# A change to a kernel

A Trainium2 kernel in Tile. Each change is traced through the code before it is run; then its result is given, and at the end why.

## The inputs

From the reference program:

~~~python
D_MODEL = 1024
BATCH = 1
SEQ = 1024
DEPTH = 1
CHUNK = 64
P_DIM = 256
SB_HEAD_DIM = 64
SB_WIDTH = 3 * D_MODEL // 8
SB_HEADS = SB_WIDTH // SB_HEAD_DIM
SB_QBLOCK = 128
ML_HEADS = 4
ML_WIDTH = 3 * D_MODEL // 8
ML_HEAD_DIM = ML_WIDTH // ML_HEADS
CONV_K = 4
SGU_WIDTH = D_MODEL - SB_WIDTH - ML_WIDTH
SGU_GROUPS = 4
SGU_GROUP_DIM = SGU_WIDTH // SGU_GROUPS
SGU_BLOCK = 128
IN_SPLITS = (SB_WIDTH, SB_WIDTH, SB_WIDTH, ML_WIDTH, ML_WIDTH, ML_WIDTH, ML_WIDTH, ML_HEADS, ML_HEADS, SGU_WIDTH, SGU_WIDTH)
N_IN = 3 * SB_WIDTH + 4 * ML_WIDTH + 2 * ML_HEADS + 2 * SGU_WIDTH
N_GROUPS = 4
EXPERTS_PER_GROUP = 8
N_EXPERTS = N_GROUPS * EXPERTS_PER_GROUP
TOP_K = 2
D_EXPERT = D_MODEL // 4
MOE_BLOCK = 512
EPS = 1e-6
kernel_name = "hymba_style_sb_mlstm_gmlp_hmoe_ple"
F32 = jnp.float32
~~~

The reference program's inputs, by name, type and shape:

~~~text
x: float32 [1, 1024, 1024]
p: float32 [1, 1, 1024, 256]
norm1_g: float32 [1, 1024]
w_in: float32 [1, 1024, 3208]
conv_w: float32 [1, 4, 768]
conv_b: float32 [1, 768]
igate_b: float32 [1, 4]
fgate_b: float32 [1, 4]
mnorm_g: float32 [1, 384]
sb_out_g: float32 [1, 384]
sgu_ln_g: float32 [1, 256]
sgu_ln_b: float32 [1, 256]
sgu_w: float32 [1, 4, 128, 128]
sgu_b: float32 [1, 4, 128]
sgu_out_g: float32 [1, 256]
w_out: float32 [1, 1024, 1024]
norm2_g: float32 [1, 1024]
router_gw: float32 [1, 1024, 4]
router_gb: float32 [1, 4]
router_ew: float32 [1, 1024, 32]
router_eb: float32 [1, 32]
w_gate: float32 [1, 32, 1024, 256]
w_up: float32 [1, 32, 1024, 256]
w_down: float32 [1, 32, 256, 1024]
ple_norm_g: float32 [1, 1024]
ple_gate_w: float32 [1, 1024, 1024]
ple_proj_w: float32 [1, 256, 1024]
final_g: float32 [1024]
~~~

## The kernel

This version passes the check below. Parts that the changes do not touch are left out, as marked.

~~~python
import math
from contextlib import ExitStack
import concourse.bass as bass
import concourse.tile as tile
from concourse import mybir
from concourse.bass import ds
from concourse.masks import make_identity
from concourse._compat import with_exitstack
F32 = mybir.dt.float32
F16 = mybir.dt.float16
I32 = mybir.dt.int32
AF = mybir.ActivationFunctionType
OP = mybir.AluOpType
# ... lines 14 to 16 left out
P = 128
S = 1024
D = 1024
NT = S // P
# ... lines 21 to 35 left out
NE = 32
EPG = 8
DE = 256
# ... lines 39 to 54 left out
def hybrid_kernel(ctx, tc, x, p, norm1_g, w_in, conv_w, conv_b, igate_b, fgate_b, mnorm_g, sb_out_g,
# ... lines 56 to 60 left out
    def pool(c, name, bufs=1, side="left", space=None):
# ... lines 62 to 65 left out
    ps = pool(ctx, "ps", 1, space=PSUM)
# ... lines 67 to 69 left out
    def bank(which, name, dt=F32, n=512):
        i = turn.get(which, 0)
        turn[which] = i + 1
        b = which[i % len(which)]
        return ps.tile([P, n], dt, tag="b" + b, name=name)
# ... lines 75 to 79 left out
    def rsq(ms, n, cnt, name, tag):
        a = small.tile([P, n], F32, name=name + "a", tag=tag + "a")
        nc.vector.tensor_scalar(a, ms, 1.0 / cnt, EPS, op0=OP.mult, op1=OP.add)
# ... lines 83 to 89 left out
    def split(hi, lo, src, scale):
        nc.scalar.activation(hi, src, AF.Copy, scale=scale)
        nc.vector.scalar_tensor_tensor(lo, src, scale, hi, op0=OP.mult, op1=OP.subtract)
    def mm3(o, a, w, first, last):
        nc.tensor.matmul(o, a[0], w[0], start=first, stop=False)
# ... lines 95 to 105 left out
    nc.gpsimd.affine_select(negm, negm, pattern=[[-1, P]], compare_op=OP.is_gt, fill=-60000.0,
                            base=0, channel_multiplier=1)
    wmask = const.tile([P, P], F32, name="wmask")
    nc.vector.memset(wmask, 0.0)
    nc.gpsimd.affine_select(wmask, wmask, pattern=[[1, P]], compare_op=OP.is_ge, fill=-1e30,
                            base=0, channel_multiplier=-1)
    tri = const.tile([P, P], F16, name="tri")
    nc.vector.memset(tri, 1.0)
    nc.gpsimd.affine_select(tri, tri, pattern=[[1, P]], compare_op=OP.is_gt, fill=0.0,
                            base=0, channel_multiplier=-1)
# ... lines 116 to 122 left out
    zqk = dram.tile([2 * WM, S], F32, name="zqk")
    zvb = dram.tile([S, HM * (DM + 1)], F32, name="zvb")
    zob = dram.tile([S, WM], F32, name="zob")
    zyc = dram.tile([S, WU], F32, name="zyc")
    mxd = dram.tile([NT * HM, P], F32, name="mxd")
    dcd = dram.tile([NT * HM, 1], F32, name="dcd")
    hn2s = dram.tile([S, 2 * D], F16, name="hn2s")
    h2s = dram.tile([S, D], F32, name="h2s")
    pps = dram.tile([S, D], F32, name="pps")
    tab = dram.tile([S * NE, 4], I32, name="tab")
    ys = dram.tile([2 * S, D], F32, name="ys")
    arena = pool(ctx, "arena").tile([P, 36 * S], F16, name="arena")
# ... lines 135 to 147 left out
        def tile(self, shape, dt, tag, name=None, bufs=None):
            offs = self.tags[tag]
            self.n[tag] += 1
            return view(offs[(self.n[tag] - 1) % len(offs)], shape, dt)
    hTh = view(0, [P, KT, S], F16)
    hTl = view(16384, [P, KT, S], F16)
# ... lines 154 to 156 left out
    def awake(n, which="7"):
        pz = bank(which, f"awake{n}")
# ... lines 159 to 179 left out
    def split_w(W):
        def lo(h, l, st):
            nc.vector.scalar_tensor_tensor(l, st, SW, h, op0=OP.mult, op1=OP.subtract)
            W[3]()
        for n in range(KT // 2):
            if n:
                lo(*W[2][n - 1])
# ... lines 187 to 189 left out
        lo(*W[2][-1])
    def proj(name, m, n, ops, halves=True):
        pz = bank("012", name)
# ... lines 193 to 217 left out
    at = pool(cA, "at", 2, "right")
# ... lines 219 to 243 left out
    def qk_tiles(j):
        if j % 2:
            return [wol[:, 2 * n:2 * n + 2] for n in range(3)]
        return [qkp.tile([P, 2, S], F16, name=f"{n}{j}", tag=n) for n in ("QH", "QL", "KS")]
    QKS = [qk_tiles(0)]
    with ExitStack() as cx:
# ... lines 250 to 261 left out
        def turned(t):
            sl = slice(t * P, t * P + P)
            pts = []
            for k0 in (0, 4):
                pt = bank("56", f"pt{t}{k0}")
# ... lines 267 to 281 left out
        def others_turned():
            pv = bank("56", "pvec")
            nc.tensor.transpose(pv[:, :64], vrow, ident[:64, :64])
            nc.vector.tensor_copy(vec, pv[:, :64])
            pt = bank("56", "psw")
# ... lines 287 to 346 left out
    def sgu(i):
# ... lines 348 to 360 left out
        nc.gpsimd.tensor_tensor(vf, vf, lgb[:, 1], op=OP.add)
        yield
        yield
        pm = bank("012", f"pm{i}")
# ... lines 365 to 368 left out
        for g in range(NG):
            gs = slice(g * 64, g * 64 + 64)
            nc.vector.scalar_tensor_tensor(yc[:, gs], pm[:, gs], vec[:, 46 + g:47 + g], u[:, gs],
                                           op0=OP.add, op1=OP.mult)
# ... lines 373 to 389 left out
        live = []
# ... lines 391 to 425 left out
    def conv_out(pz, jj, half):
        if half == 0:
            cxs[jj] = ev.tile([P, S + 3], F32, name=f"cx{jj}", tag="cx")
# ... lines 429 to 434 left out
        ca = ev.tile([P, S], F32, name=f"ca{jj}", tag="ca", bufs=3)
        cw = lambda tp: vec[:, 16 + 6 * tp + jj:17 + 6 * tp + jj]
        nc.vector.tensor_scalar(ca, cx_[:, 3:], cw(3), vec[:, 40 + jj:41 + jj], op0=OP.mult, op1=OP.add)
        nc.vector.scalar_tensor_tensor(ca, cx_[:, 2:2 + S], cw(2), ca, op0=OP.mult, op1=OP.add)
        yield
        for tp in (1, 0):
            nc.vector.scalar_tensor_tensor(ca, cx_[:, tp:tp + S], cw(tp), ca, op0=OP.mult, op1=OP.add)
        sg = ev.tile([P, S], F32, name=f"cs{jj}", tag="ca", bufs=3)
# ... lines 443 to 455 left out
    def gate_rows():
# ... lines 457 to 466 left out
        pt = bank("012", "grt")
# ... lines 468 to 470 left out
        nc.vector.tensor_scalar(li, pt[:R, 0:P], gb[:, 0:1], None, op0=OP.add)
        nc.vector.tensor_scalar(lf, pt[:R, P:2 * P], gb[:, 1:2], None, op0=OP.add)
# ... lines 473 to 479 left out
        nc.vector.tensor_tensor_scan(m0, lf, li, -1e30, op0=OP.add, op1=OP.max)
        nc.vector.tensor_tensor_scan(ga, one1[:R].to_broadcast([R, P]), lf, 0.0, op0=OP.mult, op1=OP.add)
        yield
        pt = bank("012", "gre")
# ... lines 484 to 486 left out
        be = mi[:, HM + R:2 * R + HM]
        nc.vector.tensor_copy(be, pt[0:1, 0:R])
        for h in range(HM):
            nc.vector.tensor_tensor_scan(mi[:, HM + h:HM + R:HM], be[:, h::HM], pt[0:1, R + h:2 * R:HM], 0.0,
                                         op0=OP.add, op1=OP.max)
        yield
        pt = bank("012", "grm")
# ... lines 494 to 496 left out
        nc.vector.scalar_tensor_tensor(m0, ga, gb[:, 3:4], m0, op0=OP.add, op1=OP.max)
# ... lines 498 to 506 left out
        pt = bank("012", "grc")
        for n, e in enumerate((li, e1, e2, e3)):
# ... lines 509 to 517 left out
        live = [fetch(0), fetch(1)]
# ... lines 519 to 523 left out
    class Step:
        def __init__(self, h, i):
            self.h, self.i, self.n = h, i, (i + 1) * P
        def scores(self):
# ... lines 528 to 531 left out
            for s0 in range(0, n, 512):
                m = min(512, n - s0)
                pz = bank("34", f"z{h}{i}{s0}")
# ... lines 535 to 540 left out
        def clamp(self):
            self.w = 512 if self.n <= 512 else S
            self.zc = at.tile([P, self.w], F32, name=f"zc{self.h}{self.i}", tag=f"zc{self.w}")
            for s0, m, pz in self.z:
                nc.vector.tensor_scalar(self.zc[:, s0:s0 + m], pz[:, :m], 0.125, ZCLAMP, op0=OP.mult, op1=OP.min)
        def softplus(self):
            self.sp = at.tile([P, self.w], F32, name=f"sp{self.h}{self.i}", tag=f"sp{self.w}", bufs=1)
            nc.scalar.activation(self.sp[:, :self.n], self.zc[:, :self.n], AF.Exp)
            nc.scalar.activation(self.sp[:, :self.n], self.sp[:, :self.n], AF.Ln, bias=one1)
        def sums(self):
            n, sp = self.n, self.sp[:, :self.n]
            nc.vector.tensor_tensor_scan(sp[:, ::-1], one1.to_broadcast([P, n]), sp[:, ::-1],
                                         0.0, op0=OP.mult, op1=OP.add)
# ... lines 554 to 556 left out
        def turned(self):
            h, i = self.h, self.i
            self.t = []
            for s0 in range(0, i + 1, 4):
                m = min(4, i + 1 - s0)
                pt = bank("56", f"at{h}{i}{s0}")
# ... lines 563 to 565 left out
        def high(self):
            self.a = []
            for s, (m, pt) in enumerate(self.t):
                ah = at.tile([P, 512], F16, name=f"ah{self.h}{self.i}{s}", tag="ah", bufs=3)
                nc.scalar.activation(ah[:, :m * P], pt[:, :m * P], AF.Copy)
                self.a.append(ah)
        def low(self):
            for s, (m, pt) in enumerate(self.t):
                al = at.tile([P, 512], F16, name=f"al{self.h}{self.i}{s}", tag="al", bufs=3)
                nc.vector.tensor_tensor(al[:, :m * P], pt[:, :m * P], self.a[s][:, :m * P], op=OP.subtract)
                self.a[s] = [(self.a[s][:, b * P:(b + 1) * P], al[:, b * P:(b + 1) * P]) for b in range(m)]
        def values(self):
            self.pa = bank("7", f"av{self.h}{self.i}")[:, :P].rearrange("p (l d) -> p l d", l=2)
            for sb, (ah, al) in enumerate(sum(self.a, [])):
# ... lines 580 to 582 left out
        def finish(self):
            h, i = self.h, self.i
            nc.vector.tensor_reduce(ya[:, i, h * DA:(h + 1) * DA], self.pa.rearrange("p l d -> p d l"),
                                    axis=AX.X, op=OP.add)
# ... lines 587 to 596 left out
    class Rows:
        def __init__(self, c):
            self.c, self.sl, self.early = c, slice(c * P, c * P + P), c < 2
        def tile(self, shape, tag, bufs=1):
            if self.early:
                return wp.tile(shape, F32, tag)
            return m3.tile(shape, F32, name=f"{tag}{self.c}", tag=tag, bufs=bufs)
        def bank(self, which, name):
            return bank("012" if self.early else which, name)
# ... lines 606 to 636 left out
        def decay(self):
            for h in range(HM):
                nc.vector.scalar_tensor_tensor(self.WT[:, h], self.WT[:, h], COLS[:, 0, self.c, h:h + 1], wmask,
                                               op0=OP.add, op1=OP.min)
            nc.scalar.activation(self.WT, self.WT, AF.Exp)
        def scores(self):
            c, qk = self.c, self.qk
            pS = self.bank("2", f"pS{c}")
            for h in range(HM):
                nc.tensor.matmul(pS[:, h * P:(h + 1) * P], qk[:, HM + h], qk[:, h], start=True, stop=True)
            if c < NT - 1:
                pk = self.bank("3", f"pkt{c}")
# ... lines 649 to 657 left out
        def reads(self):
            c = self.c
            pn = self.bank("4", f"pn{c}")
# ... lines 661 to 663 left out
            if c:
                pi = self.bank("5", f"pi{c}")
# ... lines 666 to 668 left out
                nc.vector.tensor_tensor(nd, nd, v97(pn), op=OP.add)
# ... lines 670 to 682 left out
        def state(self):
# ... lines 684 to 686 left out
            pc = self.bank("3", f"pcs{c}")
# ... lines 688 to 692 left out
            else:
                for h in range(HM):
                    nc.vector.scalar_tensor_tensor(Cst[:, h], Cst[:, h], DC[:, c, h:h + 1], pc[:DM, h * 97:(h + 1) * 97],
                                                   op0=OP.mult, op1=OP.add)
# ... lines 697 to 704 left out
        def turned(self):
# ... lines 706 to 708 left out
            for a, y in enumerate((ya[:, t], self.yb)):
                pt = bank("67", f"yt{t}{a}")
# ... lines 711 to 714 left out
            for a, pt in enumerate(pts):
                split(self.yT[:, 0, 4 * a:4 * a + 4], self.yT[:, 1, 4 * a:4 * a + 4], pt, 1.0)
        def out_mm(self, nh, j0=0, j1=KT):
            ns = slice(nh * 512, nh * 512 + 512)
            if j0 == 0:
                self.po = bank("01", f"po{self.c}{nh}")
            for j, k in list(enumerate(KMAP))[j0:j1]:
                mm3(self.po, (self.yT[:, 0, j], self.yT[:, 1, j]), (woh[:, k, ns], wol[:, k, ns]), j == 0, j == KT - 1)
        def residual(self, nh):
            t = self.c
            if nh == 0:
                self.h2 = o3.tile([P, D], F32, name=f"h2{t}", tag="h2")
            ns = slice(nh * 512, nh * 512 + 512)
            nc.vector.scalar_tensor_tensor(self.h2[:, ns], self.po, ISW, self.xt[:, ns], op0=OP.mult, op1=OP.add)
            if nh:
                if t < NT - 1:
                    nc.sync.dma_start(h2s[self.sl, :], self.h2)
                tap("h2", lambda d: d[self.sl, :], self.h2)
                self.r = rnorm(self.h2, D, f"ro{t}", "no")
        def normed(self):
            t = self.c
            nc.vector.scalar_tensor_tensor(self.xt, self.h2, self.r, g2, op0=OP.mult, op1=OP.mult)
            self.hl = o2.tile([P, 2, D], F16, name=f"hl{t}", tag="hl")
            nc.scalar.activation(self.hl[:, 0], self.xt, AF.Copy)
            eng = nc.vector if t == NT - 1 else nc.gpsimd
            eng.tensor_tensor(self.hl[:, 1], self.xt, self.hl[:, 0], op=OP.subtract)
            eng = nc.gpsimd if t == NT - 1 else nc.sync
            eng.dma_start(hn2s[self.sl, :], self.hl.rearrange("p a n -> p (a n)"))
        def hidden(self):
            t = self.c
            self.hT = o2.tile([P, 2, KT, P], F16, name=f"h2T{t}", tag="h2T", bufs=1)
            for a in range(2):
                pt = bank("67", f"h2t{t}{a}", F16, 1024)
                for k in range(KT):
                    nc.tensor.transpose(pt[:, k * P:(k + 1) * P], self.hl[:, a, k * P:(k + 1) * P], identh)
                (nc.vector.tensor_copy if a and t < NT - 1 else nc.scalar.copy)(self.hT[:, a], pt.rearrange("p (k t) -> p k t", t=P))
        def logits(self):
            t = self.c
            pr = self.pr = bank("5", f"pr{t}")[:, :72].rearrange("p (a n) -> p a n", a=2)
            for k in range(KT):
                nc.tensor.matmul(pr.rearrange("p a n -> p (a n)"), self.hT[:, 0, k], wr[:, k].rearrange("p a n -> p (a n)"),
                                 start=(k == 0), stop=False)
                nc.tensor.matmul(pr[:, 0, :], self.hT[:, 1, k], wr[:, k, 0], start=False, stop=(k == KT - 1))
        def route(self):
            t = self.c
            ls = small.tile([P, 36], F32, name=f"ls{t}", tag="ls")
            nc.vector.tensor_reduce(ls, self.pr.rearrange("p a n -> p n a"), axis=AX.X, op=OP.add)
            lt = small.tile([P, 36], F32, name=f"lt{t}", tag="lt")
            nc.vector.scalar_tensor_tensor(lt, ls, ISW, rb, op0=OP.mult, op1=OP.add)
            tap("lg", lambda d: d[self.sl, :], lt)
            sm = self.sm = lambda n, name, dt=F32: small.tile([P, n], dt, name=f"{name}{t}", tag=name)
            gl, el = lt[:, 0:4], lt[:, 4:36]
            gm = sm(1, "gm")
            nc.vector.tensor_reduce(gm, gl, axis=AX.X, op=OP.max)
            eq = sm(4, "eq")
            nc.vector.scalar_tensor_tensor(eq, gl, gm, wi, op0=OP.is_equal, op1=OP.mult)
            top = sm(1, "top")
            nc.vector.tensor_reduce(top, eq, axis=AX.X, op=OP.max)
            nc.vector.tensor_scalar(eq, eq, top, -1e30, op0=OP.is_lt, op1=OP.mult)
            em = sm(NE, "em")
            nc.vector.tensor_tensor(em.rearrange("p (g e) -> p g e", e=EPG), el.rearrange("p (g e) -> p g e", e=EPG),
                                    eq.unsqueeze(2).to_broadcast([P, 4, EPG]), op=OP.add)
            mx = sm(8, "mx")
            nc.vector.max(mx, em)
            ix = sm(8, "ix", mybir.dt.uint32)
            nc.vector.max_index(ix, mx, em)
            xf = sm(2, "xf")
            nc.vector.tensor_copy(xf, ix[:, 0:2])
            self.M = [sm(NE, "M1"), sm(NE, "M2")]
            for k in range(2):
                nc.vector.tensor_scalar(self.M[k], ei, xf[:, k:k + 1], None, op0=OP.is_equal)
            self.Mh = sm(NE, "Mh", F16)
            nc.vector.tensor_tensor(self.Mh, self.M[0], self.M[1], op=OP.add)
            self.top, self.lt, self.gm = mx, lt, gm
        def weights(self):
            t, sm, mx = self.c, self.sm, self.top
            gx = sm(4, "gx")
            nc.vector.tensor_scalar(gx, self.lt[:, 0:4], self.gm, None, op0=OP.subtract)
            gs = sm(1, "gs")
            nc.scalar.activation(gx, gx, AF.Exp, accum_out=gs)
            dx = sm(1, "dx")
            nc.vector.tensor_tensor(dx, mx[:, 1:2], mx[:, 0:1], op=OP.subtract)
            nc.scalar.activation(dx, dx, AF.Exp)
            dn = sm(1, "den")
            nc.vector.scalar_tensor_tensor(dn, dx, 1.0, gs, op0=OP.add, op1=OP.mult)
            nc.vector.reciprocal(dn, dn)
            nc.vector.tensor_scalar(vf32[:, t, 0, 2:3], dn, ISW, None, op0=OP.mult)
# ... lines 802 to 814 stand in the diff
            sf = sm(2, "sf")
# ... lines 816 to 833 stand in the diff
            si = self.sm(2, "si", I32)
            for k in range(2):
                nc.gpsimd.tensor_copy(si[:, k:k + 1], self.sf[:, k:k + 1])
                s_ = nc.gpsimd.indirect_dma_start(
                    out=tab, out_offset=bass.IndirectOffsetOnAxis(ap=si[:, k:k + 1], axis=0),
                    in_=vals[:, t, k, :], in_offset=None)
                for o in sc:
                    tc.declare_no_dep(s_.ins, o.ins, reason="distinct rows")
                sc.append(s_)
    def projections():
        jobs = (("wu0", [(CUC, WU)], lambda W: proj_uv(0, W)),
                ("wu1", [(CUC + WU, WU)], lambda W: proj_uv(1, W)),
                ("w1", [(CQA + P, P), (CKA + P, P)], lambda W: proj_qk(1, W, QKS[1], 0, 1)),
                ("wc0", [(CQB, WM)], lambda W: proj_conv(0, W)),
                ("w2", [(CQA + 2 * P, P), (CKA + 2 * P, P)], lambda W: proj_qk(2, W, QKS[2], 0, 1)),
                ("wob", [(COB, WM + 8)], proj_ob),
                ("wc1", [(CKB, WM)], lambda W: proj_conv(1, W)),
                ("wvb", [(CVB, WM)], proj_vb))
        W = load_w(*jobs[0][:2])
        for _ in split_w(W):
            pass
        nxt, sp = None, []
        def run(groups, first, name):
            for g, (mms, then) in enumerate(groups):
                for pz in mms:
                    if pz is not None:
                        fresh.append(then(pz))
                    yield
                if g == first:
                    sp.append(split_w(nxt))
                    side.append(sp[0])
            for g in sp:
                for _ in g:
                    pass
                state[name] = 1
            sp.clear()
        for n, job in enumerate(jobs):
            if job[0] in ("w1", "w2"):
                QKS.append(qk_tiles(int(job[0][1])))
            groups = job[2](W)
            nxt = load_w(*jobs[n + 1][:2]) if n + 1 < len(jobs) else None
            yield from run(groups, 0 if nxt else -1, nxt and jobs[n + 1][0])
            W = nxt
    KMAP = (0, 1, 2, 6, 3, 4, 5, 7)
    T = [Rows(c) for c in range(NT)]
    with tc.manual_schedule(engines=FOUR):
        todo = projections()
        NJ, NS, NSLOT = 88, HA * NT, 56
        steps = [Step(h, i) for h in range(HA) for i in (0, 7, 1, 6, 2, 5, 3, 4)]
        done = 0
        def stage(s, *fns):
            if 0 <= s < NS:
                for f in fns:
                    getattr(steps[s], f)()
        m2, wo = None, w_out_all()
        for s in range(NSLOT + 2):
            if state["sgu"] and state["wvb"]:
                if wo is not None:
                    side.append(wo)
                    wo = None
            if m2 is None and state["conv"] == 6 and state["gates"] and state["vb"] > 1:
                cU.close()
                cL.close()
                cM = ExitStack()
                m2 = pool(cM, "m2", 2)
                for t in range(2):
                    T[t].load_m()
                    T[t].load_y()
                DC = m2.tile([DM, NT, HM], F32, name="DC", bufs=1)
                Cst = m2.tile([DM, HM, DM + 1], F32, name="Cst", bufs=1)
                nc.sync.dma_start(DC, bass.AP(tensor=dcd.tensor, offset=dcd.offset, ap=[[0, DM], [1, HM * NT]])
                                  .rearrange("p (s h) -> p s h", h=HM))
                first = s
            if m2 is not None and s - first in (1, 3):
                side.append(T[(s - first) // 2].chunk())
            for g in fresh:
                if next(g, side) is not side:
                    side.append(g)
            fresh.clear()
            advance(quick)
            stage(s - 7, "finish")
            stage(s - 1, "clamp")
            stage(s - 5, "high")
            stage(s - 3, "weights")
            stage(s - 1, "softplus")
            stage(s - 2, "sums")
            stage(s - 5, "low")
            advance()
            want = min(NJ, NJ * (s + 1) // NSLOT)
            if done < want:
                next(todo)
                done += 1
            stage(s - 6, "values")
            while done < want:
                next(todo)
                done += 1
            stage(s - 4, "turned")
            stage(s, "scores")
            advance(quick)
            if DEBUG:
                print(s, done, state, m2 is not None, wo is None)
        while side:
            advance()
    cA.close()
    for t in T:
        t.early = False
    ready = [view(o, [P, 2 * D], F32) for o in (0, 8192, 16384, 24576, 32768)]
    gpool = Slots(gh=(40960, 49152), gl=(57344, 65536))
    m3 = pool(cM, "m3", 1)
    cO = ExitStack()
    o2 = pool(cO, "o2", 2, "right")
    lo = pool(cO, "lo", 1, "right")
    o3 = pool(cO, "o3", 2, "right")
    g2 = lo.tile([P, D], F32, name="g2")
    wr = lo.tile([P, KT, 2, 36], F16, name="wr")
    rb = lo.tile([P, 36], F32, name="rb")
    T[0].load_x()
    T[1].load_x()
    nc.gpsimd.dma_start(g2, rows(norm2_g, D))
    wrs = view(65536, [P, KT, 36], F32)
    nc.sync.dma_start(wrs[:, :, 0:4], router_gw[0].rearrange("(k q) n -> q k n", q=P))
    nc.sync.dma_start(wrs[:, :, 4:36], router_ew[0].rearrange("(k q) n -> q k n", q=P))
    split(wr[:, :, 0], wr[:, :, 1], wrs, SW)
    nc.gpsimd.dma_start(rb[:, 0:4], rows(router_gb, 4))
    nc.gpsimd.dma_start(rb[:, 4:36], rows(router_eb, 32))
    fill = view(69632, [P, NE * S // P // 4, 4], I32)
    nc.gpsimd.memset(fill, 0)
    nc.gpsimd.memset(fill[:, :, 0:2], BIG)
    for a in range(4):
        nc.gpsimd.dma_start(tab.rearrange("(a q r) c -> a q r c", q=P, a=4)[a], fill)
    wi = lo.tile([P, 4], F32, name="wi")
    nc.gpsimd.iota(wi, pattern=[[-1, 4]], base=4, channel_multiplier=0, allow_small_or_imprecise_dtypes=True)
    ei = lo.tile([P, NE], F32, name="ei")
    nc.gpsimd.iota(ei, pattern=[[1, NE]], base=0, channel_multiplier=0, allow_small_or_imprecise_dtypes=True)
    vals = const.tile([P, NT, 2, 4], I32, name="vals")
    for k in range(2):
        nc.gpsimd.iota(vals[:, :, k, 0], pattern=[[P, NT]], base=0, channel_multiplier=1)
# ... lines 971 to 979 stand in the diff
    nc.gpsimd.iota(tok, pattern=[[P, NT]], base=0, channel_multiplier=1, allow_small_or_imprecise_dtypes=True)
    first = const.tile([P, 2], I32, name="first")
    Macc = const.tile([P, NE], F16, name="Macc")
    nc.vector.memset(Macc, 0.0)
    sc = []
    ysc = []
    class Expert:
        def __init__(self, e, w, g, wx=None, tb=None, xg=None):
            self.e, self.w, self.g, self.wx, self.tb, self.xg = e, w, g, wx, tb, xg
            self.st, self.slot = [None] * 3, [None] * 3
            self.ids = first[:, e:e + 1] if e in (0, 1) else None
        def fetch(self, slot, a, q=nc.sync):
            self.slot[a] = slot
            self.st[a] = slot.rearrange("p (k n) -> p k n", k=KT if a < 2 else 2)
            q.dma_start(self.st[a], self.w[a].rearrange("(k q) n -> q k n", q=P))
        def free(self, a, now=True):
            if now and self.e != "o":
                ready.append(self.slot[a])
        def split_g(self, a, half=None):
            if a == 0 and not half:
                self.gw = [self.g.tile([P, KT, 2 * DE], F16, name=f"g{p_}{self.e}", tag=f"g{p_}") for p_ in "hl"]
            cs = slice(a * DE, (a + 1) * DE)
            ks = slice(0, KT) if half is None else slice(half * 4, half * 4 + 4)
            split(self.gw[0][:, ks, cs], self.gw[1][:, ks, cs], self.st[a][:, ks], SW)
            self.free(a, half != 0)
        def split_d(self):
            if self.e == "o":
                self.dw = [xg.rearrange("p a k n -> p (a k n)").rearrange("p (k n) -> p k n", k=2) for xg in xgs[1:3]]
            elif self.e == 0:
                self.dw = [yaf[:, a * D:(a + 1) * D].bitcast(F16).rearrange("p (k n) -> p k n", k=2) for a in range(2)]
            else:
                self.dw = [self.wx.tile([P, 2, D], F16, name=f"d{p_}{self.e}", tag=f"d{p_}", bufs=NDW) for p_ in "hl"]
            split(self.dw[0], self.dw[1], self.st[2], SW)
            self.free(2)
        def gather(self):
            if self.ids is None:
                self.ids = self.tb[:, 0:1]
            nc.gpsimd.indirect_dma_start(
                out=self.xg.rearrange("p a k n -> p (a k n)"), out_offset=None, in_=hn2s,
                in_offset=bass.IndirectOffsetOnAxis(ap=self.ids, axis=0),
                bounds_check=S - 1, oob_is_err=False)
        def turned(self):
            self.xT = xgs[0] if self.e == "o" else self.wx.tile([P, 2, KT, P], F16, name=f"xT{self.e}", tag="xT", bufs=1)
            for a in range(2):
                pt = bank("01", f"xt{self.e}{a}", F16, 1024)
                for k in range(KT):
                    nc.tensor.transpose(pt[:, k * P:(k + 1) * P], self.xg[:, a, k], identh)
                (nc.vector.tensor_copy if a else nc.scalar.copy)(self.xT[:, a], pt.rearrange("p (k t) -> p k t", t=P))
        def up(self, a=None):
            if not a:
                self.pg = bank("23", f"pg{self.e}")
            cs = slice(0, 2 * DE) if a is None else slice(a * DE, a * DE + DE)
            for k in range(KT):
                mm3(self.pg[:, cs], (self.xT[:, 0, k], self.xT[:, 1, k]), (self.gw[0][:, k, cs], self.gw[1][:, k, cs]),
                    k == 0, k == KT - 1)
        def act(self):
            sg_ = self.wx.tile([P, DE], F32, name=f"sgl{self.e}", tag="sgl", bufs=1)
            nc.scalar.activation(sg_, self.pg[:, :DE], AF.Silu, scale=ISW)
            self.hm = self.wx.tile([P, DE], F32, name=f"hm{self.e}", tag="hm")
            nc.vector.scalar_tensor_tensor(self.hm, self.pg[:, DE:], ISW, sg_, op0=OP.mult, op1=OP.mult)
        def hidden(self):
            ph = bank("4", f"ph{self.e}")
            for k in range(2):
                nc.tensor.transpose(ph[:, k * P:(k + 1) * P], self.hm[:, k * P:(k + 1) * P], ident)
            self.hT = self.wx.tile([P, 2, 2, P], F16, name=f"hT{self.e}", tag="hT")
            split(self.hT[:, 0], self.hT[:, 1], ph[:, :2 * P].rearrange("p (k t) -> p k t", t=P), 1.0)
        def down(self):
            self.pd = []
            for nh in range(2):
                ns = slice(nh * 512, nh * 512 + 512)
                pd = bank("56", f"pd{self.e}{nh}")
                for k in range(2):
                    mm3(pd, (self.hT[:, 0, k], self.hT[:, 1, k]), (self.dw[0][:, k, ns], self.dw[1][:, k, ns]),
                        k == 0, k == 1)
                self.pd.append(pd)
        def scaled(self):
            self.yo = self.wx.tile([P, D], F32, name=f"yo{self.e}", tag="yo", bufs=1 if self.e == "o" else NYO)
            for nh, pd in enumerate(self.pd):
                nc.scalar.activation(self.yo[:, nh * 512:nh * 512 + 512], pd, AF.Copy, scale=self.tb.bitcast(F32)[:, 2:3])
        def scatter(self):
            s_ = nc.gpsimd.indirect_dma_start(
                out=ys, out_offset=bass.IndirectOffsetOnAxis(ap=self.tb[:, 1:2], axis=0),
                in_=self.yo, in_offset=None, bounds_check=2 * S - 1, oob_is_err=False)
            if self.e != "o":
                for o in ysc:
                    tc.declare_no_dep(s_.ins, o.ins, reason="distinct rows")
                ysc.append(s_)
        def run(self):
            for a in range(3):
                self.fetch(self.wx.tile([P, 2 * D], F32, name="wst", tag="wst"), a)
                if a < 2:
                    self.split_g(a)
                else:
                    self.split_d()
            self.gather()
            for f in (self.turned, self.up, self.act, self.hidden, self.down, self.scaled, self.scatter):
                f()
    E = [Expert(e, (w_gate[0, e], w_up[0, e], w_down[0, e]), gpool) for e in range(NE)]
    yaf = ya.rearrange("p t n -> p (t n)")
    parts = [(0, 0), (0, 1), (1, 0), (1, 1), (0, 2)]
    for e in range(NE):
        if e + 2 <= SEQ:
            parts += [(e + 2, 0), (e + 2, 1)]
        if e:
            parts += [(e, 2)]
        if SEQ <= e < NE - 1:
            parts += [(e + 1, 0), (e + 1, 1)]
    def feed(n, q=nc.sync):
        for _ in range(n):
            e, a = parts.pop(0)
            E[e].fetch(ready.pop(0), a, q)
    feed(len(ready))
    def at_(c, f, *a):
        if 0 <= c < NT:
            getattr(T[c], f)(*a)
    with tc.manual_schedule(engines=FOUR):
        T[0].turned()
        T[2].decay()
        T[2].load_y()
        for s in range(2, NT + 1):
            at_(s, "scores")
            at_(s - 1, "turned")
            at_(s + 1, "load_y")
            at_(s - 2, "out_mm", 0)
            at_(s - 3, "normed")
            if s > 2:
                at_(s - 1, "load_x")
            at_(s, "reads")
            at_(s - 4, "hidden")
            at_(s - 2, "residual", 0)
            at_(s - 2, "out_mm", 1)
            at_(s, "scale")
            for i in HALVES.get(s, ()):
                E[i // 4].split_g(i % 4 // 2, i % 2)
                if i % 2:
                    feed(1)
            at_(s, "gated")
            at_(s, "state")
            at_(s - 2, "residual", 1)
            at_(s - 5, "placed")
            at_(s + 1, "decay")
            at_(s - 4, "logits")
            at_(s - 4, "route")
            at_(s - 4, "weights")
            at_(s + 2, "load_m")
        n = NT - 1
        T[n - 2].hidden()
        T[n].out_mm(0)
        T[n - 1].normed()
        T[n - 3].placed()
        T[n - 2].logits()
        T[n].residual(0)
        T[n].out_mm(1)
        T[n - 2].route()
        T[n - 2].weights()
        T[n - 1].hidden()
# ... lines 1136 to 1155 stand in the diff
    fg, g3 = yaf[:, 0:D], yaf[:, D:2 * D]
    ws3 = pool(ctx, "ws3")
    kept, spare = [], [ws3.tile([P, 2 * D], F32, name=f"ws3{i}") for i in range(3)]
    if NWS3 > 3:
        spare.append(pool(ctx, "ws4").tile([P, 2 * D], F32, name="ws4"))
    ws2 = pool(ctx, "ws2", 1, "right")
    c5 = ExitStack()
    xgp = pool(ctx, "xgp", 1, "right")
    tabs = xgp.tile([P, NE, 4], I32, name="tabs")
    cnt = xgp.tile([1, NE], F32, name="cnt")
    mxi = xgp.tile([1, 1], I32, name="mxi")
    cnti = xgp.tile([1, NE], I32, name="cnti")
    mxc = xgp.tile([1, 1], F32, name="mxc")
    zero = const.tile([P, 1], F16, name="zero")
    def counts():
        pcn = bank("2", "pcn")[:, :NE]
        nc.tensor.matmul(pcn, ones, Macc, start=True, stop=True)
        nc.vector.tensor_copy(cnt, pcn[0:1])
        nc.vector.tensor_scalar(zero, Macc[:, 0:1], 0.0, None, op0=OP.mult)
        nc.vector.tensor_reduce(mxc, cnt, axis=AX.X, op=OP.max)
        nc.vector.tensor_copy(cnti, cnt)
        nc.vector.tensor_copy(mxi, mxc)
        nc.gpsimd.dma_start(tabs, tab[0:P * NE].rearrange("(q e) c -> q e c", e=NE))
    xgs = [xgp.tile([P, 2, KT, P], F16, name=f"xg{i}") for i in range(NX - 1)]
    xgs.append(yaf[:, 2 * D:].bitcast(F16).rearrange("p (a k n) -> p a k n", a=2, k=KT))
    spare[3:3] = [ws2.tile([P, 2 * D], F32, name=f"ws2{i}") for i in range(NWS2)]
    ready[0:0] = spare[:EARLY]
    feed(EARLY)
    for e in range(2):
        E[e].xg = xgs[e]
    with tc.manual_schedule(engines=FOUR):
        E[0].gather()
        E[1].gather()
        T[n].weights()
        T[n].send()
        counts()
        for xg in xgs[2:]:
            nc.vector.tensor_copy(xg.rearrange("p a k n -> p (a k n)"), zero.to_broadcast([P, 2 * D]))
        E[0].split_d()
    def at_e(e, f, *a):
        if 0 <= e < NE:
            getattr(E[e], f)(*a)
    over = nc.values_load(mxi, min_val=0, max_val=S)
    with tc.If(over > CAP):
        with tc.tile_pool(name="ovc", bufs=1, side="right") as ovc:
            with tc.For_i(0, NE) as e:
                with tc.For_i(1, S // CAP) as b:
                    n_e = nc.values_load(cnti[:, ds(e, 1)], min_val=0, max_val=S)
                    with tc.If(n_e > b * CAP):
                        tb = ovc.tile([P, 4], I32, name="tbo")
                        nc.gpsimd.dma_start(tb, tab.rearrange("(b q e) c -> b q e c", q=CAP, e=NE)[ds(b, 1), :, ds(e, 1), :]
                                            .rearrange("b q e c -> q (b e c)"))
                        sq = lambda w: w[0, ds(e, 1)].rearrange("o k n -> (o k) n")
                        Expert("o", (sq(w_gate), sq(w_up), sq(w_down)), ovc, ovc, tb, xgs[-1]).run()
    wx = pool(c5, "wx", 2, "right")
    for e in range(NE):
        E[e].tb, E[e].xg, E[e].wx = tabs[:, e], xgs[e % NX], wx
    def refill(e):
        while len(kept) < KEEP(e) and ready:
            kept.append(ready.pop(0))
        feed(min(len(ready), len(parts)))
    def slot():
        return (kept or ready).pop(0)
    h3s = []
    def load_h3(t, q=nc.sync):
        h3 = ((hp, pin, pws)[t // 2] if t < 6 else Y[1]).rearrange("p (t n) -> p t n", t=2)[:, t % 2]
        q.dma_start(h3, h2s[t * P:(t + 1) * P, :])
        h3s.append(h3)
    pg_ = []
    def gate_w(nh, n, *parts):
        if n == 0 and "h" in parts:
            pg_.append([gpool.tile([P, KT, 2 * DE], F16, name=f"pg{a}{nh}", tag=f"g{a}") for a in "hl"])
        hi, lo = (w[:, :, n * DE:(n + 1) * DE] for w in pg_[nh])
        if "h" in parts:
            nc.scalar.activation(hi, pst[2 * nh + n].rearrange("p (k n) -> p k n", k=KT), AF.Copy, scale=SW)
        if "l" in parts:
            nc.vector.scalar_tensor_tensor(lo, pst[2 * nh + n].rearrange("p (k n) -> p k n", k=KT), SW, hi, op0=OP.mult, op1=OP.subtract)
    ptr = {}
    def embed_t(g):
        ptr[g] = bank("27", f"ptr{g}")
# ... lines 1236 to 1240 left out
    class Gate:
        def __init__(self, t):
            self.t, self.sl = t, slice(t * P, t * P + P)
        def embed_mm(self, nh):
# ... lines 1245 to 1247 left out
            pd = bank("47", f"ppd{self.t}{nh}")
# ... lines 1249 to 1258 left out
        def add(self):
            for a in range(2):
                nc.vector.tensor_tensor(self.h3, self.h3, self.y0[:, a], op=OP.add)
# ... lines 1262 to 1266 left out
        def turned(self):
            t = self.t
            self.hT = g5.tile([P, 2, KT, P], F16, name=f"h3T{t}", tag="h3T")
            for k0 in range(0, KT, 4):
                pt = bank("01", f"h3t{t}{k0}")
# ... lines 1272 to 1274 left out
        def mm(self, nh):
            if nh == 0:
                self.gt = g5.tile([P, D], F32, name=f"gt{self.t}", tag="gt")
            self.pg = bank("2356", f"pgt{self.t}{nh}")
            for k in range(KT):
                mm3(self.pg, (self.hT[:, 0, k], self.hT[:, 1, k]), (pg_[nh][0][:, k], pg_[nh][1][:, k]), k == 0, k == KT - 1)
        def gate(self, nh):
            ns = slice(nh * 512, nh * 512 + 512)
            nc.scalar.activation(self.gt[:, ns], self.pg, AF.Tanh, scale=0.5 * ISW)
            nc.vector.scalar_tensor_tensor(self.gt[:, ns], self.gt[:, ns], 1.0, self.pq[:, ns], op0=OP.add, op1=OP.mult)
            nc.vector.scalar_tensor_tensor(self.h3[:, ns], self.gt[:, ns], 0.5, self.h3[:, ns], op0=OP.mult, op1=OP.add)
# ... lines 1286 to 1290 left out
        def out(self):
# ... lines 1292 to 1297 left out
            nc.vector.tensor_tensor(self.sq[:, 0:1], self.sq[:, 0:1], self.sq[:, 1:2], op=OP.add)
# ... lines 1299 to 1310 left out
    with tc.manual_schedule(engines=FOUR):
# ... lines 1312 to 1331 left out
        for e in range(SEQ, NE):
# ... lines 1333 to 1336 left out
            if e == NE - 2:
# ... lines 1338 to 1341 left out
            if e == NE - 1:
# ... lines 1343 to 1359 left out
            if e == NE - 1:
# ... lines 1361 to 1393 left out
        G[0].add()
# ... lines 1395 to 1403 left out
        G[1].add()
        G[1].norm()
        nc.gpsimd.dma_start(fg, rows(final_g, D))
        for t in range(NT + 1):
# ... lines 1408 to 1413 left out
            if t:
                at_g(t + 2, "add")
# ... lines 1416 to 1422 left out
            else:
                G[1].turned()
                G[2].add()
# ... lines 1426 to 1431 left out
def kernel(**inputs):
# ... lines 1433 to 1443 left out
    for i, (shape, dtype) in enumerate(_OUTS):
# ... lines 1445 to 1451 left out
~~~

## The check

Each version is built for the chip and then run in the instruction-level simulator with its race detector on. The run must end, and the outputs must be finite and agree with the reference within bounds. A version can fail by a data race, a semaphore race, a deadlock, NaN or inf, wrong values, a read of memory that it has not written, or a refusal by the build. The simulator fills memory that was never written with NaN and refuses most reads of bytes that still belong to an earlier tile. Tile gives a tile its slot at its first write; tiles of one tag take their slots in the order in which the code first writes them, while other ready work may be reordered; a deadlock over slots is found when the kernel is built.

## Change 1, to the kernel above

~~~diff
--- before.py
+++ after.py
@@ -802,13 +802,13 @@
             nc.vector.scalar_tensor_tensor(vf32[:, t, 1, 2:3], dx, ISW, dn, op0=OP.mult, op1=OP.mult)
         def slots(self, which="4"):
             t, sm, M = self.c, self.sm, self.M
-            pp_ = bank(which, f"ppos{t}")
-            if t:
-                T[t - 1].count(pp_[:, NE:NE + 2])
-                nc.vector.tensor_tensor(early, early, pp_[:, NE:NE + 2], op=OP.add)
-            pp_ = pp_[:, :NE]
+            pp_ = bank(which, f"ppos{t}")[:, :NE]
             nc.tensor.matmul(pp_, tri, self.Mh, start=True, stop=False)
             nc.tensor.matmul(pp_, ones, Macc, start=False, stop=True)
+            at = sm(2, "at")
+            nc.vector.scalar_tensor_tensor(at, self.Mh[:, 0:2], -S, pp_[:, 0:2], op0=OP.mult, op1=OP.add)
+            for e in range(2):
+                nc.vector.tensor_scalar(marked[:, t % 2, e], places, at[:, e:e + 1], None, op0=OP.is_equal)
             nc.vector.tensor_tensor(Macc, Macc, self.Mh, op=OP.add)
             slot = sm(NE, "slot")
             nc.vector.scalar_tensor_tensor(slot, pp_, float(NE), ei, op0=OP.mult, op1=OP.add)
@@ -816,18 +816,16 @@
             for k in range(2):
                 nc.vector.scalar_tensor_tensor(M[k], M[k], 1.0, slot, op0=OP.mult, op1=OP.mult, accum_out=sf[:, k:k + 1])
             self.sf = sf
-        def marks(self):
-            s1 = self.sm(2, "s1")
-            nc.vector.tensor_scalar(s1, self.sf, -1.0, None, op0=OP.add)
-            for e, f in enumerate((self.sf, s1)):
-                nc.vector.tensor_scalar(marked[:, e], places, f[:, 0:1], None, op0=OP.is_equal)
-                nc.vector.scalar_tensor_tensor(marked[:, e], places, f[:, 1:2], marked[:, e], op0=OP.is_equal, op1=OP.add)
-        def count(self, o):
+        def count(self, which="4"):
+            t = self.c
+            pid = bank(which, f"pid{t}")[:, :2]
             for e in range(2):
-                nc.tensor.matmul(o[:, e:e + 1], marked[:, e], tok[:, self.c:self.c + 1], start=True, stop=True)
+                nc.tensor.matmul(pid[:, e:e + 1], marked[:, t % 2, e], tok[:, t:t + 1], start=True, stop=True)
+            nc.vector.tensor_tensor(first if t == NT - 1 else early, early, pid, op=OP.add)
         def placed(self, which="4"):
+            if self.c:
+                T[self.c - 1].count(which)
             self.slots(which)
-            self.marks()
             self.send()
         def send(self):
             t = self.c
@@ -971,9 +969,9 @@
         nc.gpsimd.iota(vals[:, :, k, 1], pattern=[[P, NT]], base=k * S, channel_multiplier=1)
     nc.gpsimd.memset(vals[:, :, :, 3:4], 0)
     vf32 = vals.bitcast(F32)
-    places = lo.tile([P, P], F32, name="places")
-    nc.gpsimd.iota(places, pattern=[[NE, P]], base=0, channel_multiplier=0, allow_small_or_imprecise_dtypes=True)
-    marked = lo.tile([P, 2, P], F16, name="marked")
+    places = lo.tile([P, P], F16, name="places")
+    nc.gpsimd.iota(places, pattern=[[1, P]], base=-S, channel_multiplier=0, allow_small_or_imprecise_dtypes=True)
+    marked = lo.tile([P, 2, 2, P], F16, name="marked")
     early = lo.tile([P, 2], F32, name="early")
     nc.vector.memset(early, 0.0)
     tok = lo.tile([P, NT], F16, name="tok")
@@ -1136,20 +1134,17 @@
         T[n - 2].placed("01")
         T[n].residual(1)
         T[n - 1].logits()
+        T[n].normed()
         T[n - 1].route()
-        T[n].normed()
         T[n - 1].weights()
         T[n - 1].placed("01")
         T[n].hidden()
         nc.gpsimd.dma_start(h2s[T[n].sl, :], T[n].h2)
         T[n].logits()
         T[n].route()
+        T[n - 1].count("2")
         T[n].slots("01")
-        T[n].marks()
-        pid = bank("2", "pid")[:, :2]
-        T[n].count(pid)
-        nc.vector.tensor_tensor(early, early, pid, op=OP.add)
-        nc.vector.tensor_copy(first, early)
+        T[n].count("2")
     cO.close()
     cM.close()
     cR.close()
~~~

### Trace

1. Hunks in order.
 - `slots`: `pp_` shrinks to 32 columns. The inner `T[t - 1].count(...)` leaves. New `at` (`small`, F32 [P,2]) and two `is_equal` writes to `marked[:, t % 2, e]`.
 - `marks` is removed, with tag `s1`. `count` now takes its own PSUM tile `pid{t}` through `bank(which, ...)`, runs two matmuls and adds into `early`, or into `first` at t=7.
 - `placed` calls `T[c-1].count(which)` before `slots(which)`.
 - `places` becomes F16 with base -S and step 1. `marked` becomes [P,2,2,P] F16.
 - Tail: `T[n].normed()` moves ahead of `T[n-1].route()`. `T[n-1].count("2")` and `T[n].count("2")` are placed around `T[n].slots("01")`. The copy into `first` goes.

2. Does the new marking find the same tokens? `tri` keeps j - p > 0, so `pp_` is the exclusive prefix plus `Macc`, which is the position. For a chosen token `at = pos - 1024`, and `places` holds j - 1024 for j = 0..127. They match exactly at j = pos. With pos = 127 the value is -897, the last entry; with pos = 128 it is -896, no match. An unchosen token has `at >= 0`, no match. The integers -1024..-897 are exact in F16, so the marks agree with the old ones.

3. Are the operands legal? `at` reads `Mh` from SBUF and `pp_` from PSUM, so there is one PSUM tensor input, which the Trainium skill's PSUM page allows on VectorE. The pointer scalar `at[:, e:e+1]` is F32. The t=7 add takes F32 SBUF and F32 PSUM and writes I32 SBUF. The values are token numbers up to 1023, exact after conversion. `-S` is a Python int where neighbours pass floats; nothing printed shows the builder rejecting it.

4. Is every tile counted once, from the right half of `marked`? T1..T6 `placed` count T0..T5. The tail counts T6, then T7. `placed(1)` reads half 0, then `slots(1)` writes half 1. `placed(2)` reads half 1, then `slots(2)` rewrites half 0, whose reader was issued one trip earlier and is tracked by Tile. For T7: count(6) reads half 0, slots(7) writes half 1, count(7) reads half 1. All eight are covered, and the last writes `first` before `E[0].gather()`.

5. Do the two `start=True` matmuls in `pid` disturb each other? The columns are 0 and 1. A second `first_mm` clears bits only, and column 0 is complete, so its data stays.

6. Space: `places` goes from 512 to 256 bytes and `marked` from 512 to 1024, a net +256 bytes in `lo`. `at` replaces `s1` in size. The total cannot be formed from the printed lines.

7. Banks in the main loop. `placed` there uses "4" for both `pid` and `ppos`. Trip s=6 (t=1): `pid0` takes tag b4, two matmuls, then VectorE adds to `early`. Next `ppos1` takes b4 once that add has released it. The add stands before the `slots` work on VectorE, so the chain advances. `pn` in b4 is read inside `reads`, issued earlier in the trip. T4's `placed()` in the tail has the same form.

8. Banks in the tail with "01". `turn` is kept per `which` string, and `bank` alternates b0 and b1 for "01". The pool has `bufs=1`, one slot per tag. The order of users is:
 - `T[n].out_mm(0)`: `po70` on turn k, call its bank X;
 - `T[n].residual(0)` reads it;
 - `T[n].out_mm(1)`: `po71` on turn k+1, bank Y;
 - `T[n-2].route()`, `weights()` draw no bank, and `T[n-1].hidden()` uses "67";
 - `T[n-2].placed("01")`;
 - `T[n].residual(1)`, whose line `scalar_tensor_tensor(self.h2[:, ns], self.po, ISW, ...)` is the read of `po71`.
 Before the change `placed("01")` made one draw, `ppos5`, on turn k+2: bank X, already read by `residual(0)`. Now it makes two. `pid4` draws turn k+2, bank X. `ppos5` draws turn k+3, bank Y.

9. Is bank Y free when `ppos5` is first written? The first write is `matmul(pp_, tri, self.Mh, start=True, ...)`. It needs the single slot of Y's tag, held by `po71` until its last reader, `residual(1)`. That reader is issued on VectorE after all of `placed(5)`.

10. Could VectorE reach `residual(1)` first? Ahead of it on VectorE stand the `at` operation and `slot`, both reading `ppos5`, and the `marked` writes. VectorE is strict FIFO by the Trainium skill's tensor engine page, so nothing passes them on the chip. The block runs under `tc.manual_schedule(engines=FOUR)`, which by its name and use keeps the written order, so the scheduler would not hoist `residual(1)`. The cycle is: TensorE's `tri` matmul waits for the release of `po71`; the release waits for `residual(1)`; `residual(1)` waits behind `at`; `at` waits for the `tri` matmul. Parity does not depend on where k starts, since the gap between `po71` and `ppos5` is exactly two turns.

11. The remaining "01" draws: `T[6].placed("01")` takes `pid5` then `ppos6`, and `slots("01")` takes `ppos7`. All come after `residual(1)`, and each `pid` is consumed by its own add. `pid6`, `pid7` and `pcn` follow one another in bank 2, each read before the next. These would be sound.

12. The moved `normed` for T7: `self.r` and `h2` come from `residual(1)`, above it. `hl7` takes the slot of `hl5`, whose transposes were issued in `T[n-2].hidden()`. It needs nothing from `route(6)`.

13. Weighing: the arithmetic, the coverage of counts and the halves of `marked` hold. The second draw from "01" inside `T[5].placed` lands on the bank of the still unread `po71`, and its release stands behind the consumers of the new tile. This is met on every schedule that keeps the written VectorE order. The forecast is a slot deadlock, found at build.

Verdict before the run: it deadlocks (chance of passing: 5 in 100).

### Result

The version deadlocked.

~~~text
DeadlockException: Deadlock detected!
Tile ppos5_6494 (needed by I-6495, InstMatmult from kernel.py::806) is waiting for a slot of tag 'b1' of pool 'ps' (bufs=1); all of that tag's slots are held by po71_6407.
If the tiles on a line above must be live at the same time, raise bufs= for their tag or give some of them another tag.
  line 1442, in kernel: with _tile.TileContext(nc) as tc:
~~~

## Trying a fix

Steps 8 to 10 found it. Tag `b1` is bank Y: `po71` holds its one slot, and `ppos5`, written by the `tri` matmul of I-6495, is the second "01" draw in `T[n - 2].placed("01")`. The repair keeps `pid4` out of the "01" rotation, as the tail's own counts do.

~~~diff
--- before.py
+++ after.py
@@ -825,5 +825,5 @@
         def placed(self, which="4"):
             if self.c:
-                T[self.c - 1].count(which)
+                T[self.c - 1].count("2" if which == "01" else which)
             self.slots(which)
             self.send()
~~~

`pid4` and `pid5` now use bank 2, so `ppos5` draws the bank that `residual(0)` already read, while `ppos6` and `ppos7` come after `residual(1)`. The earlier rotation of "01" returns. The new risk is bank 2: `pS7` is likely read by the left-out lines of the last full trip, and every `pid` is read by its own add before the next draw. What remains is an untested fault in the marking, such as the small `-S` scalar or space. Chance of passing: 90 in 100.

The patched version passed the check.

The pass confirms that taking `pid4` out of "01" breaks the cycle. It cures the fault; the patched version was not run on a chip. The change stays whole. What is given up is the caller's choice of bank for the count: "01" now means bank 2 there, which `pS7` used before. The patch moves `pid5` as well; moving `pid4` alone was not tested. Writing `T[n].residual(1)` ahead of `T[n - 2].placed("01")` is another place to mend, so keeping `pid4` out of "01" is not the only repair; it was not run.

## Why change 1 failed

The deciding rule is that a tile can take a single-slot tag only when the last reader of the tile that holds it can run without the new tile. It comes from the message and from `bank` with pool `ps`; VectorE's strict FIFO is from the Trainium skill's tensor engine page. Before the change, `placed` drew only once there, so `ppos5` took the tag of `po70`, already read by `residual(0)`.

On a chip. The build stops while the instructions are being ordered, so no program exists and nothing reaches a chip.

The trace in hindsight. Steps 8 to 10 decided it, and they hold. Step 10 read "by its name and use" that `manual_schedule` keeps the written order, and the result agrees with that reading. The pass of the patched version settles, for the check, the doubts of steps 2 to 6 and 12: the marks, the I32 write to `first`, the integer `-S`, the space and the moved `normed`. Of step 11, `ppos6` and `ppos7` ran from "01" and passed; its claim about `pid5` in "01" is not run, since the patch moved that tile to bank 2.

To carry over. When a helper that draws from a rotating set of single-slot tags gains or loses a draw, recount the turns at every call site, and check that the last use of the tile that holds each tag can run without the new tile. A final read written ahead of the new tile's first write is the simple case; where `tc.manual_schedule` keeps the written order, one that stands on its engine behind a consumer of the new tile closes a cycle.
